# A change to a kernel

A Trainium2 kernel in Tile for eight cores. Each change is traced through the code before it is run; then its result is given, and at the end why.

## The inputs

From the reference program:

~~~python
D_MODEL = 1024
BATCH = 1
SEQ = 512
DEPTH = 2
N_MIXERS = 2
N_A = (DEPTH + 1) // 2
N_B = DEPTH // 2
D_RNN = D_MODEL
LRU_BLOCKS = 16
LRU_BW = D_RNN // LRU_BLOCKS
LRU_CONV = 4
LRU_C = 8.0
RWKV_N = 64
RWKV_H = D_MODEL // RWKV_N
R_DECAY = 64
R_AAA = 64
R_GATE = 160
GN_EPS = 64e-5
D_FF = 3 * D_MODEL
FFN_CONV = 3
RMS_EPS = 1e-6
kernel_name = 'hybrid_rglru_rwkv7_convffn'
~~~

The reference program's inputs, by name, type and shape, before any split over the cores:

~~~text
x: bfloat16 [1, 512, 1024]
lru_norm: bfloat16 [1, 1024]
lru_w_in: bfloat16 [1, 1024, 2048]
lru_b_in: bfloat16 [1, 2048]
lru_conv_w: bfloat16 [1, 4, 1024]
lru_conv_b: bfloat16 [1, 1024]
lru_gate_w: bfloat16 [1, 2, 16, 64, 64]
lru_gate_b: bfloat16 [1, 2, 16, 64]
lru_lambda: bfloat16 [1, 1024]
lru_w_out: bfloat16 [1, 1024, 1024]
lru_b_out: bfloat16 [1, 1024]
rwkv_norm: bfloat16 [1, 1024]
rwkv_mix: bfloat16 [1, 6, 1024]
rwkv_w_rkv: bfloat16 [1, 3, 1024, 1024]
rwkv_w0: bfloat16 [1, 1024]
rwkv_w1: bfloat16 [1, 1024, 64]
rwkv_w2: bfloat16 [1, 64, 1024]
rwkv_a0: bfloat16 [1, 1024]
rwkv_a1: bfloat16 [1, 1024, 64]
rwkv_a2: bfloat16 [1, 64, 1024]
rwkv_g1: bfloat16 [1, 1024, 160]
rwkv_g2: bfloat16 [1, 160, 1024]
rwkv_k_k: bfloat16 [1, 1024]
rwkv_k_a: bfloat16 [1, 1024]
rwkv_r_k: bfloat16 [1, 16, 64]
rwkv_ln_w: bfloat16 [1, 1024]
rwkv_ln_b: bfloat16 [1, 1024]
rwkv_w_out: bfloat16 [1, 1024, 1024]
ffn_norm: bfloat16 [2, 1024]
ffn_w_up: bfloat16 [2, 1024, 6144]
ffn_conv_w: bfloat16 [2, 3, 3072]
ffn_conv_b: bfloat16 [2, 3072]
ffn_w_down: bfloat16 [2, 3072, 1024]
final_norm: bfloat16 [1024]
~~~

## The kernel

This version passes the check below. Parts that the changes do not touch are left out, as marked.

~~~python
import concourse.bass as bass
from concourse import mybir
ACT = mybir.ActivationFunctionType
OP = mybir.AluOpType
BF = mybir.dt.bfloat16
F32 = mybir.dt.float32
I32 = mybir.dt.int32
CORES = ("core_a", "core_b", "hbm")
GROUPS = [list(range(8))]
AXX = mybir.AxisListType.X
T = 128
NCH = 4
SEQ = 512
# ... lines 14 to 86 stand in the diff
        "lru_conv_w": last(3), "lru_conv_b": last(2),
        "lru_gate_w": (None, None, CORES, None, None),
        "lru_gate_b": (None, None, CORES, None),
        "lru_lambda": last(2), "lru_w_out": last(3), "lru_b_out": last(2),
        "rwkv_norm": last(2), "rwkv_mix": last(3), "rwkv_w_rkv": last(4),
        "rwkv_w0": last(2), "rwkv_w2": last(3), "rwkv_a0": last(2), "rwkv_a2": last(3),
        "rwkv_g2": last(3), "rwkv_k_k": last(2), "rwkv_k_a": last(2),
        "rwkv_r_k": (None, CORES, None), "rwkv_ln_w": last(2), "rwkv_ln_b": last(2),
# ... lines 95 to 126 stand in the diff
        vraw = [lt([64, 128], BF, "vraw0"), lt([64, 128], BF, "vraw1")]
        nrow = [0, 0]
        def vrow(name, ap, n, eng, k):
            r0 = nrow[k]
            eng.dma_start(out=vraw[k][r0:r0 + n, :], in_=ap)
# ... lines 132 to 135 left out
        idf = ct([128, 128], F32, "idf")
        GP.memset(idf[:], 0.0)
        GP.affine_select(out=idf[:], in_=idf[:], compare_op=OP.not_equal, fill=1.0, base=0,
                         pattern=[[-1, 128]], channel_multiplier=1)
        ti = wt([128, 64], I32, "ti", 1)
        si = wt([128, 64], I32, "si", 1)
        GP.iota(ti[:], pattern=[[1, 64]], base=0, channel_multiplier=0)
        GP.iota(si[:], pattern=[[0, 64]], base=0, channel_multiplier=1)
        vrow("lnorm", flat("lru_norm"), 8, GP, 0)
        vrow("lam", flat("lru_lambda"), 1, GP, 0)
        vrow("cw", flat("lru_conv_w"), 4, GP, 0)
# ... lines 147 to 153 stand in the diff
        SY.dma_start(out=w_in[:, :, 128:256], in_=wi[:, :, bass.ds(pid * 128 + 1024, 128)])
        SY.dma_start(out=w_in[:, :, 0:128], in_=wi[:, :, bass.ds(pid * 128, 128)])
        gwbd = ct([128, 2, 128], BF, "gwbd")
        V.memset(gwbd[:], 0.0)
        for n in range(2):
            A.dma_start(out=gwbd[64 * n:64 * n + 64, :, 64 * n:64 * n + 64],
                        in_=ins["lru_gate_w"][0, :, n].rearrange("g c d -> c g d"))
        xo = lt([128, NCH, 128], BF, "xo")
        SY.dma_start(out=xo[:], in_=x[0, :, bass.ds(pid * 128, 128)].rearrange("(c p) d -> p c d", p=128))
        vrow("fcw", flat("ffn_conv_w"), 18, GP, 1)
        vrow("fnorm", flat("ffn_norm"), 2, GP, 1)
        vrow("rnorm", flat("rwkv_norm"), 1, GP, 1)
        vrow("mix", flat("rwkv_mix"), 6, GP, 1)
        vrow("w0", flat("rwkv_w0"), 1, GP, 1)
        vrow("a0", flat("rwkv_a0"), 1, GP, 1)
        vrow("k_k", flat("rwkv_k_k"), 1, GP, 1)
        vrow("k_a", flat("rwkv_k_a"), 1, GP, 1)
        vrow("r_k", flat("rwkv_r_k"), 1, GP, 1)
        vrow("ln_w", flat("rwkv_ln_w"), 1, GP, 1)
        vrow("ln_b", flat("rwkv_ln_b"), 1, GP, 1)
        vrow("fin", flat("final_norm"), 1, GP, 1)
        w_lo = ct([128, 8, 128], BF, "w_lo")
# ... lines 176 to 187 stand in the diff
        def load_dn(l, r):
            SY.dma_start(out=w_dn[l][:, 6 * r:6 * r + 6, :],
                         in_=ins["ffn_w_down"][l].rearrange("(r p) c -> p r c", p=128)[:, 6 * r:6 * r + 6, :])
# ... lines 191 to 195 left out
        def load_rwkv():
            SY.dma_start(out=l1w[:, :, 0:64], in_=ins["rwkv_w1"][0].rearrange("(r p) c -> p r c", p=128))
            SY.dma_start(out=l1w[:, :, 64:128], in_=ins["rwkv_a1"][0].rearrange("(r p) c -> p r c", p=128))
            SY.dma_start(out=l1w[:, :, 128:288], in_=ins["rwkv_g1"][0].rearrange("(r p) c -> p r c", p=128))
            SY.dma_start(out=l2w[0:64, 0, :], in_=ins["rwkv_w2"][0])
            SY.dma_start(out=l2w[64:128, 1, :], in_=ins["rwkv_a2"][0])
            SY.dma_start(out=l2w[:, 2, :], in_=ins["rwkv_g2"][0, 0:128])
            SY.dma_start(out=l2w[0:32, 3, :], in_=ins["rwkv_g2"][0, 128:160])
# ... lines 204 to 208 left out
        def gate_load(src):
            if not late:
                return
            kind, i = late.pop(0)
            if kind == "rkv":
                GP.tensor_copy(w_rkv[:, i, 0, 0:1], src)
                SY.dma_start(out=w_rkv[:, i], in_=ins["rwkv_w_rkv"][0, i].rearrange("(r p) c -> p r c", p=128))
            elif kind == "ro":
                GP.tensor_copy(w_ro[:, 0, 0:1], src)
                SY.dma_start(out=w_ro[:], in_=ins["rwkv_w_out"][0].rearrange("(r p) c -> p r c", p=128))
            elif kind == "up":
                GP.tensor_copy(w_up[1][:, 0, 384 * i:384 * i + 1], src)
                load_up(1, i)
            else:
                GP.tensor_copy(w_dn[1][:, 6 * i, 0:1], src)
                load_dn(1, i)
# ... lines 225 to 272 left out
        dv = ct([128, 16], F32, "dv")
        A.activation(dv[:, 2:3], vc("lam"), ACT.Abs)
        A.activation(dv[:, 3:4], dv[:, 2:3], ACT.Exp, scale=-1.0)
        A.activation(dv[:, 4:5], dv[:, 3:4], ACT.Ln, bias=1.0)
        V.tensor_scalar(dv[:, 0:2], vec[:, rows["gb"]:rows["gb"] + 2], 0.5, None, op0=OP.mult)
        V.tensor_scalar(dv[:, 5:6], vc("lam"), -1.0, 0.0, op0=OP.mult, op1=OP.max)
        V.tensor_tensor(dv[:, 6:7], dv[:, 4:5], dv[:, 5:6], OP.add)
# ... lines 280 to 291 stand in the diff
            yield v(1, 1)
            V.tensor_scalar(ii[:, 0:n], x_.bitcast(I32), 1, None, op0=OP.logical_shift_right)
            V.tensor_scalar(h[:, 0:n], x_, -0.5, None, op0=OP.mult)
            yield v(1)
            V.tensor_scalar(y[:, 0:n].bitcast(I32), ii[:, 0:n], -1, 0x5f3759df, op0=OP.mult, op1=OP.add)
            for it in range(3 if n == 1 else 2):
                if n == 1:
# ... lines 299 to 301 left out
                    V.tensor_scalar(y[:, 0:1], t[:, 0:1], 1.5, y[:, 0:1], op0=OP.add, op1=OP.mult)
                    if it == 1:
                        break
                else:
                    yield v(1)
                    V.tensor_tensor(t[:, 0:n], y[:, 0:n], y[:, 0:n], OP.mult)
                    yield v(1)
                    V.tensor_tensor(t[:, 0:n], t[:, 0:n], h[:, 0:n], OP.mult)
# ... lines 310 to 339 stand in the diff
        evh0 = [Ev() for _ in range(NCH)]
        evU = [Ev() for _ in range(2)]
        evHS = [Ev() for _ in range(2)]
        evL = [Ev() for _ in range(2)]
        evX = Ev()
        evW = Ev()
        TL = 256
# ... lines 347 to 357 stand in the diff
            V.tensor_scalar(ms[:], ss[:], 1.0 / 1024, RMS_EPS, op0=OP.mult, op1=OP.add)
# ... lines 359 to 365 stand in the diff
                c = 2 * k + i
                for hf in range(2):
                    yield ("acq", 1)
                    pt = PS([128, 4, T], BF)
# ... lines 370 to 376 stand in the diff
                    else:
                        yield a(512)
                        A.copy(dst, pt[:])
                    yield ("rel", 1)
                yield ("set", evh0[c], 200)
        def g_w():
            yield ("V", 500)
            for j in range(4):
                V.tensor_scalar(dl[:, j, :], idb[:], vc("cw", j), None, op0=OP.mult)
            yield ("V", 1000)
            for r in range(8):
                if r < 3:
                    A.activation(w_ing[:, r, :], w_in[:, r, :], ACT.Copy, scale=vc("lnorm", r))
                else:
                    V.tensor_scalar(w_ing[:, r, :], w_in[:, r, :], vc("lnorm", r), None, op0=OP.mult)
            yield ("set", evW, 100)
            yield ("acq", 1)
            px = PS([128, NCH, T], BF)
            yield p(512)
            for c in range(NCH):
                PE.transpose(px[:, c, :], xo[:, c, :], idb[:])
            yield a(512)
            A.copy(X[:], px[:])
            yield ("rel", 1)
            yield ("set", evX, 100)
        def g_lru(c):
            t0 = c * TL
            for k in (2 * c, 2 * c + 1):
                yield ("wait", evh0[k])
            yield ("wait", evW)
            yield ("acq", 2)
            pu = PS([128, 2, TL])
# ... lines 409 to 415 stand in the diff
            yield ("set", evU[c], 0)
            if c > 0:
                yield ("wait", evU[c - 1])
            yb = wt([128, TL], BF, "yb")
            yield a(TL)
            A.activation(yb[:], pu[:, 0, :], ACT.Gelu_apprx_tanh, bias=vc("b_y"))
            pc = PS([128, TL])
            yield p(4 * TL)
            for j in range(4):
                PE.matmul(pc[:], lhsT=dl[:, j, :], rhs=U[:, t0 + j:t0 + j + TL], start=j == 0, stop=j == 3)
            xr = wt([128, TL], BF, "xr")
            yield v(TL)
            V.tensor_scalar(xr[:], pc[:], vc("cb"), None, op0=OP.add)
            yield ("rel", 1)
            pgt = PS([128, 2, TL])
            yield p(2 * TL)
# ... lines 432 to 457 left out
            A.activation(sr[:], sq[:], ACT.Sqrt)
            bt = wt([128, TL], F32, "bt")
            yield v(TL)
            V.scalar_tensor_tensor(bt[:], ti_[:], 1.0, xr[:], op0=OP.add, op1=OP.mult)
            b2 = wt([128, TL], F32, "b2")
            yield v(TL)
            V.scalar_tensor_tensor(b2[:], bt[:], 0.5, sr[:, 0, :], op0=OP.mult, op1=OP.mult)
            if c > 0:
                yield ("wait", evHS[c - 1])
            yield v(2 * TL)
            V.tensor_tensor_scan(HS[:, t0:t0 + TL], sr[:, 1, :], b2[:],
                                 0.0 if c == 0 else HS[:, t0 - 1:t0], op0=OP.mult, op1=OP.add)
            yield ("set", evHS[c], 0)
            ho = wt([128, TL], BF, "ho")
            yield v(TL)
            V.tensor_tensor(ho[:], HS[:, t0:t0 + TL], yb[:], OP.mult)
# ... lines 474 to 486 stand in the diff
            GP.tensor_scalar(df[:, j, :], idb[:], vc("fcw", j), None, op0=OP.mult)
        V.tensor_scalar(dv[:, 8:9], vc("w0"), 0.5, None, op0=OP.mult)
# ... lines 489 to 496 stand in the diff
            A.activation(s[:], X[:, c, :], ACT.Square)
            yield ("acq", 1)
# ... lines 499 to 503 left out
            V.tensor_scalar(sv[:], pn[:], 128 * RMS_EPS, None, op0=OP.add)
            yield ("rel", 1)
            yield SEND
            xchg(stat[n][c][:].rearrange("p (r o) -> p r o", o=1), sv[:], repeat="R p o -> S p R o")
            yield ("set", ev, 1300)
# ... lines 509 to 528 left out
        def ffn(l, c, n, evs):
            yield ("wait", evs)
# ... lines 531 to 534 left out
            yield ("rel", 1)
            yield SEND
            allgather(hF[l][c][:], h_[:])
            e1 = Ev()
            yield ("set", e1, 2000)
            yield ("wait", e1)
            h = hF[l][c]
            yield ("acq", 3)
            pgate = PS([128, 3, T])
            pup = PS([128, 3, T])
            for f in range(3):
                yield p(8 * T)
                for r in range(8):
                    PE.matmul(pgate[:, f, :], lhsT=w_up[l][:, r, f * 128:(f + 1) * 128], rhs=h[:, r, :],
# ... lines 549 to 555 stand in the diff
                yield p(8 * T)
                for r in range(8):
                    PE.matmul(pup[:, f, :], lhsT=w_up[l][:, r, 384 + f * 128:384 + (f + 1) * 128], rhs=h[:, r, :],
                              start=r == 0, stop=r == 7)
            if c > 0:
                yield ("wait", evG[l][c - 1])
# ... lines 562 to 570 left out
            yield a(384)
            A.activation(ge[:], pcv[:], ACT.Gelu_apprx_tanh)
# ... lines 573 to 579 stand in the diff
            yield ("set", e2, 3500)
            yield ("wait", e2)
            yield ("acq", 1)
            pd = PS([128, T])
            i = 0
            for r in range(8):
                yield p(3 * T)
                for f in range(3):
                    PE.matmul(pd[:], lhsT=w_dn[l][:, r * 3 + f, :], rhs=fhid[l][c][:, r, f, :], start=i == 0, stop=i == 23)
                    i += 1
# ... lines 590 to 596 stand in the diff
        cs = ct([128, 1 + SEQ], F32, "cs")
        GP.memset(cs[:, 0:1], 0.0)
        lh = [ct([128, 3, 16], BF, f"lh{c}") for c in range(NCH)]
        for c in range(NCH):
            GP.memset(lh[c][:], 0.0)
        evH1 = [Ev() for _ in range(NCH)]
        evcs = [Ev() for _ in range(NCH)]
        evS = [Ev() for _ in range(NCH)]
        st = [dict() for _ in range(NCH)]
        HP = [slice(0, 64), slice(64, 128)]
        v3 = lambda ap: ap.rearrange("p (s t) -> p s t", s=2)
        def g_lora(c, ev_in, evE, evTA):
            s_ = st[c]
            t0 = c * T
            yield ("wait", ev_in)
# ... lines 612 to 633 left out
            yield ("wait", e)
# ... lines 635 to 654 left out
            if c > 0:
                yield ("wait", evcs[c - 1])
# ... lines 657 to 668 left out
            E = wt([128, 2, 65], F32, "E", 3)
            F = wt([128, 2, 64], F32, "F", 3)
# ... lines 671 to 676 left out
            yield ("set", evE, 0)
        def rwkv(c, evs):
            s_ = st[c]
            t0 = c * T
            if c == 0:
                yield ("acq", 1)
                pg = PS([128, 1])
                yield p(16)
                PE.matmul(pg[:], lhsT=l2w[:, 2, :], rhs=onesb[:, 0:1], start=True, stop=False)
                PE.matmul(pg[:], lhsT=l2w[:, 3, :], rhs=onesb[:, 0:1], start=False, stop=True)
                yield v(1)
                V.tensor_scalar(dv[:, 12:13], pg[:], 0.5, None, op0=OP.mult)
                yield ("rel", 1)
            yield ("wait", evs)
            pb_ = yield from norm_bc(1, c)
# ... lines 692 to 698 stand in the diff
            yield v(T / 2)
            V.tensor_tensor(xx[:], H1[:, t0:t0 + T], H1[:, 1 + t0:1 + t0 + T], OP.subtract)
            lo = wt([128, 8, 3, 16], BF, "lo", 4)
            yield v(T, T, T)
            for j in range(3):
                V.scalar_tensor_tensor(lo[:, :, j, :], xx[:].rearrange("p (s t) -> p s t", s=8), vc("mix", 3 + j),
                                       H1[:, 1 + t0:1 + t0 + T].rearrange("p (s t) -> p s t", s=8),
                                       op0=OP.mult, op1=OP.add)
            yield SEND
            xchg(lin[c][:], lo[:].rearrange("p s j t -> p s (j t)"), rearrange="R p S f -> S p R f")
            ev_in, evE, evTA = Ev(), Ev(), Ev()
            yield ("set", ev_in, 1600)
            yield ("spawn", g_lora(c, ev_in, evE, evTA))
            mo = wt([128, 3, T], BF, "mo", 4)
            yield v(T, T, T)
            for j in range(3):
                V.scalar_tensor_tensor(mo[:, j, :], xx[:], vc("mix", j), H1[:, 1 + t0:1 + t0 + T], op0=OP.mult, op1=OP.add)
            yield SEND
            allgather(mixg[c][:].rearrange("p r j t -> p r (j t)"), mo[:].rearrange("p j t -> p (j t)"))
            e = Ev()
            yield ("set", e, 3500)
            yield ("wait", e)
            yield ("acq", 2)
            pr = PS([128, 3, T])
            for s in (1, 0, 2):
                yield p(8 * T)
                for r in range(8):
                    PE.matmul(pr[:, s, :], lhsT=w_rkv[:, s, r, :], rhs=mixg[c][:, r, s, :], start=r == 0, stop=r == 7)
            ksq = wt([128, T], BF, "ksq")
            yield a(T)
            A.activation(ksq[:], pr[:, 1, :], ACT.Square, scale=vc("k_k"))
# ... lines 730 to 736 stand in the diff
            yield p(16)
            PE.matmul(pn[:], lhsT=ksq[:], rhs=boc[:], start=True, stop=True)
            vv = wt([128, T], BF, "vv", 3)
            yield g(T)
            GP.tensor_copy(vv[:], vr)
# ... lines 742 to 747 left out
            V.tensor_copy(rne[:], rn[:, 0:2].unsqueeze(2).to_broadcast([128, 2, 64]))
# ... lines 749 to 755 left out
            yield ("wait", evTA)
# ... lines 757 to 761 left out
            GP.tensor_scalar(ea[:], ta[:], dv[:, 10:11], dv[:, 11:12], op0=OP.mult, op1=OP.add)
# ... lines 763 to 768 left out
            yield ("wait", evE)
            E, F = s_["E"], s_["F"]
            AR = wt([128, 2, T], BF, "AR", 3)
            bb = wt([128, T], BF, "bb", 3)
            kt = wt([128, T], BF, "kt", 3)
            yield v(T, T, T, T)
            V.tensor_tensor(v3(AR[:, 0, :]), v3(kk[:]), E[:, :, 0:64], OP.mult)
            V.tensor_tensor(v3(bb[:]), v3(nk[:]), F[:], OP.mult)
# ... lines 777 to 782 stand in the diff
                V.scalar_tensor_tensor(rk[:], rr, vc("r_k"), kp[:], op0=OP.mult, op1=OP.mult)
                yield ("acq", 1)
# ... lines 785 to 790 left out
                yield ("rel", 1)
                s_["bv"] = bv
                yield ("set", ev, 0)
            evB = Ev()
            yield ("acq", 3)
# ... lines 796 to 885 left out
            yield ("wait", evZ)
# ... lines 887 to 912 left out
            if c > 0:
                yield ("wait", evS[c - 1])
# ... lines 915 to 977 left out
            yield ("wait", evB)
# ... lines 979 to 987 left out
            yield ("wait", e)
# ... lines 989 to 996 left out
        def chunk(c):
            yield ("wait", evL_t[c // 2])
            yield ("acq", 1)
            po = PS([128, T])
            o = (c % 2) * T
            yield p(8 * T)
            for r in range(8):
                PE.matmul(po[:], lhsT=w_lo[:, r, :], rhs=hidL[c // 2][:, r, o:o + T], start=r == 0, stop=r == 7)
            yield v(T)
            V.scalar_tensor_tensor(X[:, c, :], po[:], vc("b_out"), X[:, c, :], op0=OP.add, op1=OP.add)
            yield ("rel", 1)
            e = [Ev() for _ in range(4)]
            yield from norm_send(0, c, e[0])
            yield from ffn(0, c, 0, e[0])
            yield from norm_send(1, c, e[1])
            yield from rwkv(c, e[1])
            yield from norm_send(2, c, e[2])
            yield from ffn(1, c, 2, e[2])
            yield from norm_send(3, c, e[3])
            xg = wt([128, T], BF, "xg")
            yield v(T / 2)
            V.tensor_scalar(xg[:], X[:, c, :], vc("fin"), None, op0=OP.mult)
            yield ("acq", 1)
            pt = PS([128, T], BF)
            yield p(T)
            PE.transpose(pt[:], xg[:], idb[:])
            fo = wt([128, T], BF, "fout", 4)
            yield a(T)
            A.copy(fo[:], pt[:])
            yield ("rel", 1)
            yield SEND
            allgather(fin[c][:], fo[:])
            e2 = Ev()
            yield ("set", e2, 2100)
            yield ("wait", e[3])
            y = yield from norm_rstd(3, c)
            yield ("wait", e2)
            ob = fin[c][:].rearrange("p r t -> p (r t)")
            yield v(300)
# ... lines 1036 to 1043 stand in the diff
~~~

## The check

Each version is built for the chip and then run in the instruction-level simulator with its race detector on. The run must end, and the outputs must be finite and agree with the reference within bounds. A version can fail by a data race, a semaphore race, a deadlock, NaN or inf, wrong values, a read of memory that it has not written, or a refusal by the build. The simulator fills memory that was never written with NaN and refuses most reads of bytes that still belong to an earlier tile. Tile gives a tile its slot at its first write; tiles of one tag take their slots in the order in which the code first writes them, while other ready work may be reordered; a deadlock over slots is found when the kernel is built.

## Change 1, to the kernel above

~~~diff
--- before.py
+++ after.py
@@ -14,73 +14,6 @@
 KAPPA = 0.5 * 0.6065306597126334
 RMS_EPS = 1e-6
 GN_EPS = 64e-5
-class Ev:
-    def __init__(self):
-        self.t = None
-class Weaver:
-    def __init__(self, psum=8):
-        self.free = {}
-        self.streams = []
-        self.psum = psum
-    def add(self, gen, prio, t=0.0):
-        self.streams.append([gen, prio, t, None])
-    def run(self):
-        for st in self.streams:
-            st[3] = next(st[0], None)
-        while self.streams:
-            best, bk = None, None
-            progressed = False
-            for st in list(self.streams):
-                req = st[3]
-                while req is not None:
-                    k = req[0]
-                    if k == "set":
-                        req[1].t = st[2] + req[2]
-                    elif k == "wait":
-                        if req[1].t is None:
-                            break
-                        st[2] = max(st[2], req[1].t)
-                    elif k == "acq":
-                        if self.psum < req[1]:
-                            break
-                        self.psum -= req[1]
-                    elif k == "rel":
-                        self.psum += req[1]
-                    elif k == "spawn":
-                        self.streams.append([req[1], st[1], st[2], next(req[1], None)])
-                    else:
-                        break
-                    progressed = True
-                    req = next(st[0], None)
-                st[3] = req
-                if req is None:
-                    self.streams.remove(st)
-                    progressed = True
-                    continue
-                if req[0] in ("wait", "acq"):
-                    continue
-                start = max(self.free.get(req[0], 0.0), st[2])
-                key = (start, st[1])
-                if bk is None or key < bk:
-                    best, bk = st, key
-            if progressed:
-                continue
-            assert best is not None, "weave: no runnable stream"
-            req = best[3]
-            end = bk[0] + req[1]
-            self.free[req[0]] = end
-            best[2] = end + 150.0
-            best[3] = next(best[0], None)
-def v(*ns):
-    return ("V", sum(65 + n / 0.96 for n in ns))
-def a(*ns):
-    return ("A", sum(170 + n / 1.2 for n in ns))
-def p(cols):
-    return ("P", cols * 0.5)
-def g(*ns):
-    return ("G", sum(120 + 2.0 * n for n in ns))
-STAGGER = 2000.0
-SEND = ("G", 60)
 def input_shard_spec():
     last = lambda n: tuple([None] * (n - 1) + [CORES])
     return {
@@ -95,32 +28,374 @@
         "rwkv_w_out": last(3), "ffn_norm": last(2), "ffn_conv_w": last(3),
         "ffn_conv_b": last(2), "ffn_w_down": last(3), "final_norm": last(1),
     }
+class Root:
+    def __init__(self, shape, dt, make, real=None, tag=None):
+        self.shape, self.dt, self.make, self.real, self.tag = tuple(shape), dt, make, real, tag
+        self.writes, self.reads, self.users = [], [], []
+    def get(self):
+        if self.real is None:
+            self.real = self.make()
+        return self.real
+def _split(pat):
+    out, grp = [], None
+    for tok in pat.replace("(", " ( ").replace(")", " ) ").split():
+        if tok == "(":
+            grp = []
+        elif tok == ")":
+            out.append(grp)
+            grp = None
+        elif grp is not None:
+            grp.append(tok)
+        else:
+            out.append([tok])
+    return out
+class Lz:
+    def __init__(self, root, shape, box, f, dt, raw=False):
+        self.root, self.shape, self.box, self.f, self.dt, self.raw = root, tuple(shape), box, f, dt, raw
+    def __getitem__(self, idx):
+        if not isinstance(idx, tuple):
+            idx = (idx,)
+        idx = idx + (slice(None),) * (len(self.shape) - len(idx))
+        shape, box = [], []
+        for i, n in zip(idx, self.shape):
+            if isinstance(i, slice):
+                r = range(*i.indices(n))
+                shape.append(len(r))
+                box.append((r[0], r[-1] + 1))
+            else:
+                box.append((i, i + 1))
+        return Lz(self.root, shape, tuple(box) if self.raw else self.box, lambda: self.f()[idx], self.dt)
+    def rearrange(self, pat, **kw):
+        lhs, rhs = (_split(x) for x in pat.split("->"))
+        sz = dict(kw)
+        for g_, n in zip(lhs, self.shape):
+            unk = [t for t in g_ if t not in sz]
+            k = 1
+            for t in g_:
+                k *= sz.get(t, 1)
+            if unk:
+                sz[unk[0]] = n // k
+        shape = []
+        for g_ in rhs:
+            k = 1
+            for t in g_:
+                k *= sz[t]
+            shape.append(k)
+        return Lz(self.root, shape, self.box, lambda: self.f().rearrange(pat, **kw), self.dt)
+    def unsqueeze(self, d):
+        s = list(self.shape)
+        s.insert(d, 1)
+        return Lz(self.root, s, self.box, lambda: self.f().unsqueeze(d), self.dt)
+    def to_broadcast(self, shape):
+        return Lz(self.root, shape, self.box, lambda: self.f().to_broadcast(shape), self.dt)
+    def bitcast(self, dt):
+        return Lz(self.root, self.shape, self.box, lambda: self.f().bitcast(dt), dt)
+    @property
+    def free(self):
+        n = 1
+        for s in self.shape[1:]:
+            n *= s
+        return n
+def lz_of(root):
+    return Lz(root, root.shape, tuple((0, n) for n in root.shape), root.get, root.dt, raw=True)
+def _real(x):
+    if isinstance(x, Lz):
+        return x.f()
+    return x
+def _hits(a, b):
+    return all(x[0] < y[1] and y[0] < x[1] for x, y in zip(a, b))
+def _covers(a, b):
+    return all(x[0] <= y[0] and y[1] <= x[1] for x, y in zip(a, b))
+class Node:
+    def __init__(self, eng, chunk):
+        self.eng, self.chunk = eng, chunk
+        self.calls, self.preds, self.succs = [], {}, []
+        self.cost, self.lat, self.dma, self.table = 0.0, 0.0, 0.0, None
+        self.roots = []
+        self.end = None
+        self.first_of, self.last_of = [], []
+TABLES = {"Gelu_apprx_tanh": ("G",), "Tanh": ("G", "E"), "Exp": ("E",), "Ln": ("L",), "Sqrt": ("S",)}
+class Plan:
+    def __init__(self):
+        self.nodes, self.chunk, self.merge = [], 0, None
+        self.caps = {}
+    def access(self, node, lz, write):
+        root, box = lz.root, lz.box
+        if root not in node.roots:
+            node.roots.append(root)
+            root.users.append(node)
+        for n, b in root.writes:
+            if n is not node and _hits(b, box):
+                node.preds[n] = True
+        if write:
+            for n, b in root.reads:
+                if n is not node and _hits(b, box):
+                    node.preds.setdefault(n, False)
+            root.writes = [w for w in root.writes if not _covers(box, w[1])] + [(node, box)]
+            root.reads = [w for w in root.reads if not _covers(box, w[1])]
+        else:
+            root.reads.append((node, box))
+    def record(self, eng, op, fn, args, kw):
+        outs, ins_ = [], []
+        if "out" in kw:
+            outs.append(kw["out"])
+            ins_ += list(args)
+        else:
+            outs.append(args[0])
+            ins_ += list(args[1:])
+        for k, x in kw.items():
+            if k == "accum_out":
+                outs.append(x)
+            elif k != "out":
+                ins_.append(x)
+        outs = [x for x in outs if isinstance(x, Lz)]
+        ins_ = [x for x in ins_ if isinstance(x, Lz)]
+        m = self.merge
+        if (eng == "P" and m is not None and m.eng == "P" and m is self.nodes[-1] and m.chunk == self.chunk
+                and outs[0].root is m.oroot):
+            node = m
+        else:
+            node = Node(eng, self.chunk)
+            self.nodes.append(node)
+            node.oroot = outs[0].root if outs else None
+            self.merge = node
+        for x in ins_:
+            self.access(node, x, False)
+        for x in outs:
+            self.access(node, x, True)
+        node.calls.append((fn, args, kw))
+        self.price(node, eng, op, outs, ins_, args, kw)
+        return node
+    def price(self, node, eng, op, outs, ins_, args, kw):
+        if op == "dma_start":
+            o = outs[0] if outs else None
+            src = kw["in_"]
+            if o is not None:
+                n = o.free * o.shape[0] * 2
+                node.dma = max(60.0, n / (180.0 if o.shape[-1] < 256 else 340.0))
+                node.lat = 2000.0
+            else:
+                node.dma, node.lat = 800.0, 2000.0
+            node.cost = {"S": 120.0, "A": 120.0, "G": 510.0}[eng]
+            return
+        if op == "xchg":
+            o = outs[0]
+            node.dma = o.free * o.shape[0] * o.isz / 360.0
+            node.lat, node.cost = 1250.0, 100.0
+            return
+        n = max([x.free for x in outs] + [x.free for x in ins_ if x.root.tag != "const"])
+        ptr = sum(1 for x in ins_ if x.free == 1)
+        psum = any(x.root.tag == "ps" for x in outs + ins_)
+        f32 = any(x.dt in (F32, I32) and x.free > 1 for x in outs + ins_)
+        if eng == "P":
+            rhs = kw.get("rhs")
+            cols = rhs.free if rhs is not None else args[0].free
+            four = 4 if (rhs is not None and rhs.dt == F32) else 1
+            node.cost += four * max(cols, 48) * 0.58 + 4
+        elif eng == "V":
+            if op == "tensor_tensor_scan":
+                c = 69 + 2.1 * n
+            elif op == "reciprocal":
+                c = 69 + 6.3 * n
+            elif op == "scalar_tensor_tensor":
+                c = 130 + 1.04 * n
+            elif op == "tensor_tensor":
+                c = 69 + (1.04 if f32 else 0.52) * n
+            elif op == "tensor_tensor_reduce":
+                c = 69 + 1.04 * n
+            elif op in ("bn_stats", "tensor_reduce", "bn_aggr"):
+                c = 69 + 1.04 * n
+            else:
+                c = 69 + (1.04 if psum and f32 else 0.52 if f32 else 0.26) * n + 60 * ptr
+            node.cost += c
+        elif eng == "A":
+            node.cost += 51 + 0.833 * n + 47 * ptr
+            fn = args[2] if op == "activation" else None
+            node.table = TABLES.get(getattr(fn, "name", str(fn)).split(".")[-1])
+        elif eng == "G":
+            if op == "tensor_tensor":
+                c = 141 + 1.9 * n
+            elif op == "tensor_scalar":
+                c = 315 + 0.83 * n
+            else:
+                c = 123 + 0.83 * n
+            node.cost += c
+    LATS = {"V": 128.0, "A": 150.0, "P": 10.0, "G": 100.0, "S": 20.0}
+    def lat(self, a_, b_, raw):
+        if a_.dma:
+            return 0.0
+        if a_.eng == b_.eng:
+            return self.LATS[a_.eng] if raw else 0.0
+        if b_.eng == "P":
+            return 190.0
+        return 195.0 if a_.eng != "V" else 140.0
+    def order(self):
+        nodes = self.nodes
+        for n in nodes:
+            for q in n.preds:
+                q.succs.append(n)
+            n.left = len(n.preds)
+        for n in reversed(nodes):
+            tail = 0.0
+            for s in n.succs:
+                t = s.path + self.lat(n, s, s.preds[n])
+                if t > tail:
+                    tail = t
+            n.path = n.cost + n.lat + n.dma + tail
+        roots = {}
+        for n in nodes:
+            for r in n.roots:
+                roots[id(r)] = r
+        for r in roots.values():
+            r.todo = len(r.users)
+            r.live = False
+        slots = {t: [0.0] * k for t, k in self.caps.items()}
+        free = {}
+        dma_free = 0.0
+        table = None
+        ready = [n for n in nodes if n.left == 0]
+        unfinished = {}
+        for n in nodes:
+            unfinished[n.chunk] = unfinished.get(n.chunk, 0) + 1
+        out = []
+        while ready:
+            oldest = min(c for c, k in unfinished.items() if k)
+            best, bk = None, None
+            for n in ready:
+                t = free.get(n.eng, 0.0)
+                for q, raw in n.preds.items():
+                    e = q.end + self.lat(q, n, raw)
+                    if e > t:
+                        t = e
+                need = {}
+                for r in n.roots:
+                    if not r.live and r.tag in slots:
+                        need[r.tag] = need.get(r.tag, 0) + 1
+                ok = True
+                for tg, k in need.items():
+                    av = slots[tg]
+                    keep = 0 if n.chunk <= oldest else RESERVE if tg == "ps" else 1
+                    if len(av) < k + keep:
+                        ok = False
+                        break
+                    e = sorted(av)[k - 1]
+                    if e > t:
+                        t = e
+                if not ok:
+                    continue
+                key = (round(t / SLACK), -n.path)
+                if n.eng == "A" and n.table and table not in n.table:
+                    key = (round((t + TBL) / SLACK), -n.path)
+                if bk is None or key < bk:
+                    best, bk, bt = n, key, t
+            assert best is not None, "no buffer left for any ready instruction"
+            n = best
+            ready.remove(n)
+            for r in n.roots:
+                if not r.live:
+                    r.live = True
+                    if r.tag in slots:
+                        av = slots[r.tag]
+                        av.remove(min(av))
+            c = n.cost
+            if n.eng == "A" and n.table:
+                if table not in n.table:
+                    c += 1283.0
+                    table = n.table[0]
+            free[n.eng] = bt + c
+            n.end = bt + c
+            if n.dma:
+                s = max(n.end + n.lat * 0.4, dma_free)
+                dma_free = s + n.dma
+                n.end = dma_free + n.lat * 0.6
+            n.start = bt
+            unfinished[n.chunk] -= 1
+            out.append(n)
+            for r in n.roots:
+                r.todo -= 1
+                if r.todo == 0 and r.tag in slots:
+                    slots[r.tag].append(n.end + 200.0)
+            for s in n.succs:
+                s.left -= 1
+                if s.left == 0:
+                    ready.append(s)
+        assert len(out) == len(nodes)
+        out.sort(key=lambda n: n.start)
+        return out
+    def issue(self):
+        for n in self.order():
+            for fn, args, kw in n.calls:
+                fn(*[_real(x) for x in args], **{k: _real(x) for k, x in kw.items()})
+SLACK, TBL, RESERVE = 40.0, 1283.0, 2
+class Eng:
+    def __init__(self, plan, key, real):
+        self._p, self._k, self._r = plan, key, real
+    def __getattr__(self, op):
+        fn = getattr(self._r, op)
+        return lambda *args, **kw: self._p.record(self._k, op, fn, args, kw)
+def play(gen, plan):
+    for req in gen:
+        plan.merge = None
+        if req[0] == "spawn":
+            play(req[1], plan)
+def v(*ns):
+    return ("V",)
+a = p = g = v
+SEND = ("G",)
+class Ev:
+    t = None
 def kernel(tc, ins, outs):
     nc = tc.nc
     ins = {k: v[tuple(slice(None) for _ in v.shape)] for k, v in ins.items()}
-    V, A, PE, GP, SY = nc.vector, nc.scalar, nc.tensor, nc.gpsimd, nc.sync
+    plan = Plan()
+    V, A, PE = Eng(plan, "V", nc.vector), Eng(plan, "A", nc.scalar), Eng(plan, "P", nc.tensor)
+    GP, SY = Eng(plan, "G", nc.gpsimd), Eng(plan, "S", nc.sync)
     out = outs[0]
-    pid = SY.partition_id()
+    pid = nc.sync.partition_id()
     from contextlib import ExitStack
     es = ExitStack()
     with es:
-        wv = Weaver()
         cp = es.enter_context(tc.sbuf_pool(name="const", bufs=1))
-        sp = es.enter_context(tc.sbuf_pool(name="small", bufs=4))
-        lru_es = ExitStack()
-        lp = lru_es.enter_context(tc.sbuf_pool(name="lru", bufs=2))
-        cur = [lp]
+        wp = es.enter_context(tc.sbuf_pool(name="work", bufs=1))
         pp = es.enter_context(tc.psum_pool(name="psum", bufs=8))
+        plan.caps["ps"] = 8
+        CLASSES = {64: 40, 256: 24, 520: 32, 768: 12, 1280: 14, 2048: 5}
+        for k_, n_ in CLASSES.items():
+            plan.caps[f"s{k_}"] = n_
+        def nbytes(shape, dt):
+            n = 4 if dt in (F32, I32) else 2
+            for s in shape[1:]:
+                n *= s
+            return n
         def PS(shape, dt=F32):
-            return pp.tile(shape, dt, name="ps", tag="ps")
+            return lz_of(Root(shape, dt, lambda: pp.tile(shape, dt, name="ps", tag="ps"), tag="ps"))
         def ct(shape, dt, name):
-            return cp.tile(shape, dt, name=name)
+            t = cp.tile(shape, dt, name=name)
+            return lz_of(Root(shape, dt, None, real=t, tag="const"))
         def wt(shape, dt, name, bufs=2):
-            return cur[0].tile(shape, dt, name=name, tag=name, bufs=bufs)
+            b = nbytes(shape, dt)
+            k = min(c for c in CLASSES if c >= b)
+            return lz_of(Root(shape, dt, lambda: wp.tile(shape, dt, name=name, tag=f"s{k}", bufs=CLASSES[k]), tag=f"s{k}"))
         def lt(shape, dt, name):
-            return lp.tile(shape, dt, name=name, bufs=1)
+            return wt(shape, dt, name)
+        hidL = [ct([128, 8, 256], BF, f"hidL{c}") for c in range(2)]
+        stat = [[ct([128, 8], F32, f"stat{n}_{c}") for c in range(NCH)] for n in range(4)]
+        hF = [[ct([128, 8, T], BF, f"hF{l}_{c}") for c in range(NCH)] for l in range(2)]
+        big = [ct([128, 8, 3, T], BF, f"big{c}") for c in range(NCH)]
+        fhid = [big, big]
+        mixg = big
+        lin = [ct([128, 8, 48], BF, f"lin{c}") for c in range(NCH)]
+        lall = [ct([128, 8, 48], BF, f"lall{c}") for c in range(NCH)]
+        rhid = [ct([128, 8, T], BF, f"rhid{c}") for c in range(NCH)]
+        fin = hF[0]
+        w_up = [ct([128, 8, 768], BF, f"w_up{l}") for l in range(2)]
+        w_dn = [ct([128, 24, 128], BF, f"w_dn{l}") for l in range(2)]
+        l1w = ct([128, 8, 288], BF, "l1w")
+        w_rkv = ct([128, 3, 8, 128], BF, "w_rkv")
+        l2w = ct([128, 4, 128], BF, "l2w")
+        w_ro = ct([128, 8, 128], BF, "w_ro")
         x = ins["x"]
-        xt = [lt([128, 1024], BF, f"xt{c}") for c in range(NCH)]
+        xt = [hF[1][c].rearrange("p r t -> p (r t)") for c in range(NCH)]
         for c in range(NCH):
             (SY if c % 2 == 0 else A).dma_start(out=xt[c][:], in_=x[0, c * T:(c + 1) * T, :])
         rows = {}
@@ -147,7 +422,7 @@
         vrow("cb", flat("lru_conv_b"), 1, GP, 0)
         vrow("gb", flat("lru_gate_b"), 2, GP, 0)
         vrow("b_out", flat("lru_b_out"), 1, GP, 0)
-        w_in = lt([128, 8, 256], BF, "w_in")
+        w_in = w_up[1][:, :, 0:256]
         wi = ins["lru_w_in"][0].rearrange("(r p) c -> p r c", p=128)
         vrow("b_y", flat("lru_b_in")[bass.ds(pid, 1), :], 1, SY, 0)
         vrow("b_x", flat("lru_b_in")[bass.ds(pid + 8, 1), :], 1, SY, 0)
@@ -176,12 +451,6 @@
         SY.dma_start(out=w_lo[:], in_=ins["lru_w_out"][0].rearrange("(r p) c -> p r c", p=128))
         fcb = ct([1, 6 * 128], BF, "fcb")
         A.dma_start(out=fcb[:], in_=ins["ffn_conv_b"].flatten().rearrange("(o p) -> o p", o=1))
-        w_up = [ct([128, 8, 768], BF, f"w_up{l}") for l in range(2)]
-        w_dn = [ct([128, 24, 128], BF, f"w_dn{l}") for l in range(2)]
-        l1w = ct([128, 8, 288], BF, "l1w")
-        w_rkv = ct([128, 3, 8, 128], BF, "w_rkv")
-        l2w = ct([128, 4, 128], BF, "l2w")
-        w_ro = ct([128, 8, 128], BF, "w_ro")
         def load_up(l, h):
             src = ins["ffn_w_up"][l].rearrange("(r p) c -> p r c", p=128)
             SY.dma_start(out=w_up[l][:, :, 384 * h:384 * h + 384], in_=src[:, :, bass.ds(pid * 384 + 3072 * h, 384)])
@@ -280,12 +549,12 @@
         V.tensor_scalar(dv[:, 7:8], dv[:, 6:7], 4.0, None, op0=OP.mult)
         sp4 = dv[:, 7:8]
         dl = ct([128, 4, 128], BF, "dl")
-        w_ing = lt([128, 8, 256], BF, "w_ing")
+        w_ing = w_up[1][:, :, 256:512]
         def rsq_seed(x_, n):
-            h = sp.tile([128, 4], F32, name="rq_h")
-            y = sp.tile([128, 4], F32, name="rq_y")
-            t = sp.tile([128, 4], F32, name="rq_t")
-            ii = sp.tile([128, 4], I32, name="rq_i")
+            h = wt([128, 4], F32, "rq_h")
+            y = wt([128, 4], F32, "rq_y")
+            t = wt([128, 4], F32, "rq_t")
+            ii = wt([128, 4], I32, "rq_i")
             return h, y, t, ii
         def rsqrt(x_, n):
             h, y, t, ii = rsq_seed(x_, n)
@@ -310,30 +579,23 @@
                     yield v(1)
                     V.scalar_tensor_tensor(y[:, 0:n], t[:, 0:n], 1.5, y[:, 0:n], op0=OP.add, op1=OP.mult)
             return y
-        hidL = [ct([128, 8, 256], BF, f"hidL{c}") for c in range(2)]
-        stat = [[ct([128, 8], F32, f"stat{n}_{c}") for c in range(NCH)] for n in range(4)]
-        hF = [[ct([128, 8, T], BF, f"hF{l}_{c}") for c in range(NCH)] for l in range(2)]
-        big = [ct([128, 8, 3, T], BF, f"big{c}") for c in range(NCH)]
-        fhid = [big, big]
-        mixg = big
-        lin = [ct([128, 8, 48], BF, f"lin{c}") for c in range(NCH)]
-        lall = [ct([128, 8, 48], BF, f"lall{c}") for c in range(NCH)]
-        rhid = [ct([128, 8, T], BF, f"rhid{c}") for c in range(NCH)]
-        fin = hF[0]
         allbufs = (hidL + [b for s in stat for b in s] + [b for s in hF for b in s]
                    + big + lin + lall + rhid)
-        cc = es.enter_context(tc.collective(replica_groups=GROUPS, shared_outs=[b[:] for b in allbufs],
+        cc = es.enter_context(tc.collective(replica_groups=GROUPS, shared_outs=[b.root.real[:] for b in allbufs],
                                             sems=len(allbufs) + 3 * NCH))
         semi = [0]
-        def xchg(dst, src, **kw):
+        def send(dst, src, pat, how):
             s = cc.sems[semi[0]]
             semi[0] += 1
-            inc = cc.remote_dma_broadcast_einops(dst, src, remote_sem=s, **kw)
+            inc = cc.remote_dma_broadcast_einops(dst, src, remote_sem=s, **{how: pat})
             cc.wait_inc(s, inc, acquire=[dst])
+        def xchg(dst, src, **kw):
+            how, pat = next(iter(kw.items()))
+            dst.isz = 4 if dst.dt == F32 else 2
+            plan.record("G", "xchg", send, (dst, src, pat, how), {})
         def allgather(dst, src):
             xchg(dst, src, repeat="R p f -> S p R f")
         X = ct([128, NCH, T], F32, "X")
-        h0 = lt([128, 8, SEQ], BF, "h0")
         U = ct([128, 3 + SEQ], BF, "U")
         V.memset(U[:, 0:3], 0.0)
         HS = ct([128, SEQ], F32, "HS")
@@ -347,11 +609,10 @@
         def g_x0(k):
             ss = wt([128, 2], F32, "ss0", 2)
             yield a(1024)
-            junk = wt([128, 1024], BF, "junk", 1)
+            junk = rhid[k][:].rearrange("p r t -> p (r t)")
             A.activation(junk[:], xt[2 * k][:], ACT.Square, accum_out=ss[:, 0:1])
-            junk = wt([128, 1024], BF, "junk2", 1)
             yield v(1024)
-            V.tensor_tensor_reduce(junk[:], xt[2 * k + 1][:], xt[2 * k + 1][:], 1.0, 0.0, op0=OP.mult, op1=OP.add,
+            V.tensor_tensor_reduce(rhid[2 + k][:].rearrange("p r t -> p (r t)"), xt[2 * k + 1][:], xt[2 * k + 1][:], 1.0, 0.0, op0=OP.mult, op1=OP.add,
                                    accum_out=ss[:, 1:2])
             ms = wt([128, 2], F32, "ms0", 2)
             yield v(1)
@@ -359,7 +620,7 @@
             y = yield from rsqrt(ms[:], 2)
             xs = []
             for i in range(2):
-                xs.append(wt([128, 1024], BF, "xs0"))
+                xs.append(rhid[2 * i + k][:].rearrange("p r t -> p (r t)"))
                 yield v(300)
                 V.tensor_scalar(xs[i][:], xt[2 * k + i][:], y[:, i:i + 1], None, op0=OP.mult)
             for i in range(2):
@@ -370,7 +631,7 @@
                     yield p(512)
                     for r in range(4):
                         PE.transpose(pt[:, r, :], xs[i][:, (4 * hf + r) * 128:(4 * hf + r + 1) * 128], idb[:])
-                    dst = h0[:, 4 * hf:4 * hf + 4, c * T:(c + 1) * T]
+                    dst = big[2 + c // 2][:, 4 * hf:4 * hf + 4, c % 2, :]
                     if hf:
                         yield v(512)
                         V.tensor_copy(dst, pt[:])
@@ -409,7 +670,7 @@
             for j in (1, 0):
                 yield p(8 * TL)
                 for r in range(8):
-                    PE.matmul(pu[:, j, :], lhsT=w_ing[:, r, j * 128:(j + 1) * 128], rhs=h0[:, r, t0:t0 + TL],
+                    PE.matmul(pu[:, j, :], lhsT=w_ing[:, r, j * 128:(j + 1) * 128], rhs=big[2 + c][:, r, 0:2, :],
                               start=r == 0, stop=r == 7)
             yield v(TL)
             V.tensor_scalar(U[:, 3 + t0:3 + t0 + TL], pu[:, 1, :], vc("b_x"), None, op0=OP.add)
@@ -474,13 +735,11 @@
             yield SEND
             allgather(hidL[c][:], ho[:])
             yield ("set", evL[c], 2700)
-        w1 = Weaver()
         for k in range(2):
-            w1.add(g_x0(k), k)
-        w1.add(g_w(), 5)
-        for c in range(2):
-            w1.add(g_lru(c), 10 + c)
-        w1.run()
+            play(g_x0(k), plan)
+            if k == 0:
+                play(g_w(), plan)
+            play(g_lru(k), plan)
         vec_load(1)
         df = ct([128, 18, 128], BF, "df")
         for j in range(18):
@@ -489,8 +748,6 @@
         V.tensor_scalar(dv[:, 9:10], vc("a0"), 0.5, None, op0=OP.mult)
         V.tensor_scalar(dv[:, 10:11], vc("k_a"), 0.5, None, op0=OP.mult)
         V.tensor_scalar(dv[:, 11:12], vc("k_a"), -0.5, 1.0, op0=OP.mult, op1=OP.add)
-        lru_es.close()
-        cur[0] = es.enter_context(tc.sbuf_pool(name="work", bufs=2, reuse_waits="tile"))
         def norm_send(n, c, ev):
             s = wt([128, T], BF, "nsq", 4)
             yield a(T)
@@ -549,7 +806,7 @@
                               start=r == 0, stop=r == 7)
             yield a(384)
             A.copy(Gt[l][:, :, 2 + c * T:2 + (c + 1) * T], pgate[:])
-            if l == 0:
+            if l == 0 and c == 0:
                 gate_load(Gt[0][:, 0, 2 + c * T:3 + c * T])
             yield ("set", evG[l][c], 0)
             for f in range(3):
@@ -573,7 +830,9 @@
             fo = wt([128, 3, T], BF, "fo", 4)
             yield v(384)
             V.tensor_tensor(fo[:], pup[:], ge[:], OP.mult)
-            yield ("rel", 3)
+            if l == 0 and c == 0:
+                gate_load(fo[:, 0, 0:1])
+                gate_load(fo[:, 1, 0:1])
             yield SEND
             allgather(fhid[l][c][:].rearrange("p r f t -> p r (f t)"), fo[:].rearrange("p f t -> p (f t)"))
             e2 = Ev()
@@ -590,7 +849,7 @@
             yield v(T)
             V.tensor_tensor(X[:, c, :], X[:, c, :], pd[:], OP.add)
             yield ("rel", 1)
-            if l == 0:
+            if l == 0 and c == 0:
                 gate_load(X[:, c, 0:1])
         H1 = ct([128, 1 + SEQ], BF, "H1")
         GP.memset(H1[:, 0:1], 0.0)
@@ -692,7 +951,8 @@
             yield v(T)
             V.scalar_tensor_tensor(H1[:, 1 + t0:1 + t0 + T], X[:, c, :], vc("rnorm"), pb_[:], op0=OP.mult, op1=OP.mult)
             yield ("rel", 1)
-            yield ("set", evH1[c], 0)
+            if c == 0:
+                gate_load(H1[:, 1:2])
             if c > 0:
                 yield ("wait", evH1[c - 1])
             xx = wt([128, T], BF, "xx")
@@ -730,7 +990,10 @@
             rkv = wt([128, 3, T], F32, "rkv", 3)
             yield a(384)
             A.copy(rkv[:], pr[:])
-            gate_load(rkv[:, 0, 0:1])
+            if c == 0:
+                gate_load(rkv[:, 0, 0:1])
+                gate_load(rkv[:, 1, 0:1])
+                gate_load(rkv[:, 2, 0:1])
             rr, kr, vr = rkv[:, 0, :], rkv[:, 1, :], rkv[:, 2, :]
             yield ("rel", 1)
             pn = PS([128, 2])
@@ -777,6 +1040,9 @@
             V.tensor_tensor(v3(kt[:]), v3(kp[:]), F[:], OP.mult)
             V.tensor_tensor(v3(AR[:, 1, :]), v3(rr), E[:, :, 1:65], OP.mult)
             s_.update(AR=AR, kt=kt, bb=bb, vv=vv)
+            if c == 0:
+                gate_load(kt[:, 0:1])
+                gate_load(bb[:, 0:1])
             def g_bonus(ev):
                 rk = wt([128, T], BF, "rk")
                 yield v(T)
@@ -1036,8 +1302,9 @@
             V.tensor_scalar(ob, ob, y[:, 0:1], 32.0, op0=OP.mult, op1=OP.mult)
             SY.dma_start(out=out[0, c * T:(c + 1) * T, :], in_=ob)
         evL_t = [Ev(), Ev()]
-        evL_t[0].t = 0.0
-        evL_t[1].t = 6000.0
         for c in range(NCH):
-            wv.add(chunk(c), c, c * STAGGER)
-        wv.run()
+            plan.chunk = c
+            play(chunk(c), plan)
+        ET = mybir.EngineType
+        with tc.manual_schedule(engines={ET.PE, ET.Activation, ET.DVE, ET.Pool, ET.SP}):
+            plan.issue()
~~~

### Trace

1. The diff, in order.
- `Weaver`, its `Ev` and its cost helpers go.
- `Root`, `Lz`, `Node`, `Plan`, `Eng` and `play` come: every engine call is recorded, then ordered by `order()` and issued by `issue()`.
- Pools: `small`, `lru` and the late `work` are replaced by one `work` with tags s64 to s2048 (40, 24, 32, 12, 14, 5 slots). PSUM keeps 8.
- Shared buffers and weights are allocated early. `xt` becomes `hF[1]`, `w_in` and `w_ing` become columns 0:256 and 256:512 of `w_up[1]`.
- `send` is recorded as "xchg", and `cc.sems[semi[0]]` is picked at issue.
- `junk` and `xs` move to `rhid`, `h0` to `big[2]` and `big[3]`.
- The `gate_load` calls move to chunk 0.
- The end issues everything inside `manual_schedule`.

2. Does the recorder keep all dependencies? `access` adds a predecessor for each overlapping write, and for a write also each overlapping read. Lists are pruned only where the new write covers them, and the new node already depends on what is pruned. A second slice of an `Lz` inherits the larger box, which adds edges and drops none. `start` of a successor is at least `q.end`, and costs are positive, so `out.sort(key=lambda n: n.start)` stays topological. Sync itself is still derived from the real calls, in that order.

3. Do accumulation groups break under reordering? PE calls merge only between yields. `pgate` for f = 0, 1, 2 gives three nodes with disjoint boxes, each a whole start..stop group of 8. They may swap, but a completed group loses only its bits, not its data, by the Trainium skill's PSUM page. `pd` has a yield per r, 8 nodes, all with box `pd[:]`: write after write chains them. `pu` j = 1 and j = 0 are each whole groups.

4. `play` runs a spawned generator at once. Does it read what its parent writes later? `g_lora` waits on `ev_in`, set before the spawn; its `lin[c]` exchange is already recorded. `g_bonus` reads `rr` and `kp`, both made earlier. Waits on c - 1 events refer to a chunk played in full. The generator behind `evZ` is left out.

5. Slots. `order()` takes a slot at a root's first node and returns it at the end + 200 of the user placed last, while a new root starts no earlier than that. After sorting, the live count at any start is likely at most the cap, so each first write should find a slot whose users were issued before. PSUM: 8 in `caps`, `bufs=8`. If the issue order is one total order consistent with data and slots, engine queues cannot form a cycle. Whether `order()` itself meets "no buffer left" cannot be computed with bodies left out; `RESERVE` 2 for younger chunks favours the oldest chunk.

6. Do tiles fit the classes? `rkv` 3*128*4 = 1536, s2048. `E` 2*65*4 = 520, s520 exactly. `fo` 768, s768. A float32 `[128, TL]` tile is 1024, s1280. `xo` 1024, s1280. `vraw` 256, s256. No printed tile exceeds 2048.

7. Space. Work: 2560 + 6144 + 17408 (a 520-byte slot is padded to 544) + 9216 + 17920 + 10240 = 63488. The early constants: `hidL` 8192, `stat` 512, `hF` 16384, `big` 24576, `lin` and `lall` 6144, `rhid` 8192, `w_up` 24576, `w_dn` 12288, `l1w` 4608, `w_rkv` 6144, `l2w` 1024, `w_ro` 2048, together 114688. Other printed ones (X, U, HS, H1, cs, dl, dv, df, w_lo, gwbd, idf, fcb, lh) come to about 18.9 KB, `Gt` about 6 KB. The total is near 203200 against about 208 KiB usable. Some constants are left out; about 10 KB remains for them.

8. `h0` in `big`. Writer: `big[2 + c // 2][:, 4*hf:4*hf+4, c % 2, :]`, shape [128,4,128], same as `pt`. For c = 0, 1 it is big[2] planes 0, 1; for c = 3, big[3] plane 1. Reader: `big[2 + c][:, r, 0:2, :]`, 256 contiguous columns, matching `pu[:, j, :]` in count and order. All 8 r are written by both halves. The operand has free shape 2x128 against 256; the bytes are right, and a shape refusal is not shown by any line.

9. Can a peer overwrite big[2] while this core still reads it as h0? First remote write: `fhid[0][2]`. A peer sends that after its conv, which reads the last `Gt[0]` columns of chunk 1, and those need `hF[0][1]` from this core. That send needs `hidL[0]` from all, hence this core's `ho(0)`, hence `yb` and `pu` of c = 0, both j. So the reads precede the write along semaphores. For big[3], the peer needs `hF[0][3]`, which needs `hidL[1]` and so `ho(1)` and `pu(1)`. The order holds.

10. `hF[1][c]` as `xt` and `rhid` as scratch. Remote writes there come in ffn(1, c) and at the end of rwkv(c), after this core's sends for chunk c. Those need `hidL[c // 2]`, which follows the transposes of `xs` for that pair. `junk` and `xs[0]` share rhid[k], `xs[1]` uses rhid[2 + k]: k = 0 gives 0, 2; k = 1 gives 1, 3. The squares are written and then overwritten, chained by write after write. Chunk 2's `rhid[2]` was last used by k = 0, and the chain of step 9 covers it.

11. `w_in` and `w_ing` in `w_up[1]`. They are disjoint columns. The real weights arrive by `gate_load` "up", whose `GP.tensor_copy(w_up[1][:, 0, 384*i:...])` and DMA overlap the recorded reads, so both wait for the LRU matmuls. Pops: ffn(0,0) gives 1 + 2 + 1 = 4, H1 1, rkv 3, kt and bb 2, total 10. Needs by the branches: rkv 3, ro 1, up 2, and dn 24/6 = 4, total 10. Five pops precede the first `w_rkv` read; the `late` list is left out, but its branch order puts rkv first. All ten precede ffn(1, 0).

12. Semaphores. Exchanges: hidL 2, stat 16, hF 8, fhid 8, mixg 4, lin and lall 8, rhid 4, fin 4, total 54. Allocation: 42 buffers + 12 = 54. The index is taken in issue order, and every core builds the same order. Each semaphore is used once.

13. Operands. `_real` resolves top-level `Lz` arguments and keywords, and no printed call nests one in a list. `shared_outs` uses `b.root.real[:]`. `xt` calls `rearrange` on the tile itself without `[:]`; whether a tile has that method is not printed. GpSimd copies in `gate_load` read SBUF only (Gt[0], fo, X, H1, rkv, kt, bb), never PSUM.

14. Weighing. No printed line gives a certain fault. What remains is builder behaviour (the tile `rearrange`, the split matmul operand) and the unseen slot demand. The riskiest new access is the remote write of `fhid[0][2]` into big[2] holding h0, closed by the `Gt` halo wait and `allgather(hidL[c][:], ho[:])`. The forecast is a pass.

Verdict before the run: it passes the check (chance of passing: 66 in 100).

### Result

The version passed the check.

## Why change 1 passed

A near version read memory that it had not written, or went out of bounds:

~~~text
concourse.bass_interp.WorkerFailure: Worker process crashed during simulation: 1 (exit code 1), 2 (exit code 1), 3 (exit code 1), 4 (exit code 1), 5 (exit code 1), 6 (exit code 1), 7 (exit code 1), 8 (exit code 1)
Worker 1 raised RuntimeError: Attempt to read data for sbuf tensor w_rkv_152 (id: 53) accessed memory that's uninitialized
(The other workers' errors are in this exception's `raised`, and on stderr.)
~~~

From that version to this one:

~~~diff
--- before.py
+++ after.py
@@ -807,5 +807,5 @@
             yield a(384)
             A.copy(Gt[l][:, :, 2 + c * T:2 + (c + 1) * T], pgate[:])
-            if l == 0:
+            if l == 0 and c == 0:
                 gate_load(Gt[0][:, 0, 2 + c * T:3 + c * T])
             yield ("set", evG[l][c], 0)
@@ -831,5 +831,7 @@
             yield v(384)
             V.tensor_tensor(fo[:], pup[:], ge[:], OP.mult)
-            yield ("rel", 3)
+            if l == 0 and c == 0:
+                gate_load(fo[:, 0, 0:1])
+                gate_load(fo[:, 1, 0:1])
             yield SEND
             allgather(fhid[l][c][:].rearrange("p r f t -> p r (f t)"), fo[:].rearrange("p f t -> p (f t)"))
@@ -848,5 +850,5 @@
             V.tensor_tensor(X[:, c, :], X[:, c, :], pd[:], OP.add)
             yield ("rel", 1)
-            if l == 0:
+            if l == 0 and c == 0:
                 gate_load(X[:, c, 0:1])
         H1 = ct([128, 1 + SEQ], BF, "H1")
@@ -950,5 +952,6 @@
             V.scalar_tensor_tensor(H1[:, 1 + t0:1 + t0 + T], X[:, c, :], vc("rnorm"), pb_[:], op0=OP.mult, op1=OP.mult)
             yield ("rel", 1)
-            yield ("set", evH1[c], 0)
+            if c == 0:
+                gate_load(H1[:, 1:2])
             if c > 0:
                 yield ("wait", evH1[c - 1])
@@ -988,5 +991,8 @@
             yield a(384)
             A.copy(rkv[:], pr[:])
-            gate_load(rkv[:, 0, 0:1])
+            if c == 0:
+                gate_load(rkv[:, 0, 0:1])
+                gate_load(rkv[:, 1, 0:1])
+                gate_load(rkv[:, 2, 0:1])
             rr, kr, vr = rkv[:, 0, :], rkv[:, 1, :], rkv[:, 2, :]
             yield ("rel", 1)
@@ -1035,4 +1041,7 @@
             V.tensor_tensor(v3(AR[:, 1, :]), v3(rr), E[:, :, 1:65], OP.mult)
             s_.update(AR=AR, kt=kt, bb=bb, vv=vv)
+            if c == 0:
+                gate_load(kt[:, 0:1])
+                gate_load(bb[:, 0:1])
             def g_bonus(ev):
                 rk = wt([128, T], BF, "rk")
~~~

The new `play(chunk(c), plan)` records chunk 0 whole before chunk 1. `access` can only tie a read to a write recorded earlier, so every late weight load must be recorded before chunk 0's first read of that weight. This rule comes from the code.

Here chunk 0 calls `gate_load` once on `Gt[0]`, twice on `fo`, once on `X` and once on `H1`: five pops before the `w_rkv` matmuls. Those matmuls need three planes. Three pops on `rkv` and two on `kt` and `bb` make ten, equal to the branches' 3 + 1 + 2 + 4 loads, all before ffn(1, 0).

In the near version chunk 0 had only the `Gt` and `X` pops before those matmuls, and its next, `gate_load(rkv[:, 0, 0:1])`, came after them. Two pops cannot load three planes, so at least one plane's load was recorded after its read and became its successor. The message names that tensor: `w_rkv_152`, "uninitialized". The message does not say which plane was read.

The passing kernel before the change had the same few calls. Its `Weaver` interleaved four chunks, so other chunks' `Gt` and `X` calls likely popped the rest first; its issue order is not printed.

On a chip. No chip run of this version is shown, and a pass in the simulator leaves that open.

The trace in hindsight. The forecast was right. Step 11 decided it: 4 + 1 pops before the first `w_rkv` read, ten in all against ten loads, which recount correctly. Step 10 is false for `rhid[1]`: it is the scratch of k = 1, while chunk 1's sends need only `hidL[0]`, which does not follow the transposes of k = 1, so the chain given there does not order a peer's chunk 1 write after them. In step 11 the column 0 copy of the "up" load with i = 0 overlaps only the reads of `w_in`, so that overlap does not make the copy wait for the LRU matmuls; its DMA's overlap does. Step 14 ranks the `big[2]` write as riskiest, while the near version broke on the loads counted in step 11. Step 11 rests on the left-out `late` list and infers its order from the branches; step 7 guesses `Gt` and leaves other constants open; step 5 does not compute slot demand; steps 4, 10 and 12 touch left-out bodies (`evZ`, the `rhid` and `lall` sends). The pass settles the doubts on the tile's `rearrange`, the 2x128 matmul operand, total space and "no buffer left".

To carry over. When interleaved streams are replaced by a recorder that derives dependencies from recording order, count the deferred loads recorded before each weight's first read in the first stream, since loads formerly triggered by other streams now come too late.
